# A change to a kernel

A Trainium2 kernel in Tile. Each change is traced through the code before it is run; then its result is given, and at the end why.

## The inputs

From the reference program:

~~~python
D_MODEL = 1024
BATCH = 1
SEQ = 256
DEPTH = 1
DEC_BATCH = 1
DEC_SEQ = 1024
PAST_LEN = 128
N_GROUPS = 4
D_POOL = D_MODEL
D_CONV = D_MODEL
D_FNET = D_MODEL
G_POOL = D_POOL // N_GROUPS
G_FNET = D_FNET // N_GROUPS
POOL_WINDOWS = (2, 4, 8, 16)
CONV_WIDTH = 31
CONV_PAD = CONV_WIDTH // 2
D_FF = 4 * D_MODEL
D_PLE = 256
N_BRANCH = 3
D_IN = D_POOL + 2 * D_CONV + D_FNET + N_BRANCH * D_MODEL
SPLITS = (D_POOL, D_POOL + 2 * D_CONV, D_POOL + 2 * D_CONV + D_FNET)
EPS = 1e-6
kernel_name = "hybrid_pool_conv_fourier_encoder"
_first_inputs = setup_inputs
_narrow_inputs = setup_inputs
~~~

The reference program's inputs, by name, type and shape:

~~~text
x_prompt: float32 [1, 256, 1024]
x_sample: float32 [1, 1024, 1024]
p_prompt: float32 [1, 1, 256, 256]
p_sample: float32 [1, 1, 1024, 256]
norm_mix_g: float32 [1, 1024]
w_in: float32 [1, 1024, 7168]
b_gate: float32 [1, 3072]
pool_w: float32 [1, 4, 256, 256]
pool_scale: float32 [1, 1024]
conv_w: float32 [1, 31, 1024]
conv_b: float32 [1, 1024]
conv_ln_g: float32 [1, 1024]
conv_ln_b: float32 [1, 1024]
conv_out_w: float32 [1, 1024, 1024]
fnet_w: float32 [1, 4, 256, 256]
w_o: float32 [1, 1024, 1024]
norm_ff_g: float32 [1, 1024]
w_ff1: float32 [1, 1024, 4096]
w_ff2: float32 [1, 4096, 1024]
norm_ple_g: float32 [1, 1024]
w_ple_gate: float32 [1, 1024, 1024]
w_ple_proj: float32 [1, 256, 1024]
final_norm_g: float32 [1024]
~~~

## The kernel

This version passes the check below. Parts that the changes do not touch are left out, as marked.

~~~python
from collections import deque
import numpy as np
import concourse.bass as bass
import concourse.tile as tile
from concourse import mybir
F32 = mybir.dt.float32
F32R = mybir.dt.float32r
AF = mybir.ActivationFunctionType
ALU = mybir.AluOpType
P = 128
KT = 8
S = 1024
R = 256
T = S + R
SLOT = 1288
WIDE = 1328
GAP = 15
TAPS = 31
HT = (TAPS + 1) // 2
HV = 664
HC = 648
NH = T // 2
HB = ((0, 0, 320), (512, 320, 320))
NB = ((0, 512), (512, 512), (1024, 256))
EW, OW = 642, 638
EPS = 1e-6
V_GMIX, V_GFF, V_GPLE, V_GFIN, V_BG, V_PS, V_CB, V_LG, V_LB, V_CWT = 0, 8, 16, 24, 32, 56, 64, 72, 80, 88
NV = V_CWT + KT * TAPS
NEDGE = 4 * 40
NCONST = NV + P + 10 + 1 + 4 + NEDGE
class Weights:
    def __init__(self, nc, pool, units):
        self.nc, self.pool, self.units = nc, pool, units
        self.raw, self.split = {}, {}
        self.loaded = self.prepared = self.at = 0
    def load(self, upto, parts=1):
        todo = []
        while self.loaded < min(upto, len(self.units)):
            i = self.loaded
            if self.units[i][1] is not None:
                self.raw[i] = self.pool.tile([P, 1024], F32, tag="wr", bufs=2, name=f"wr{i}")
# ... lines 42 to 50 left out
    def load_into(self, tiles):
        for t in tiles:
            self.nc.sync.dma_start(out=t[:, :1024], in_=self.units[self.loaded][1])
            self.raw[self.loaded] = t[:, :1024]
            self.loaded += 1
    def prepare_parts(self, parts):
        raw = self.raw.pop(self.prepared)
        hi, lo = self.operands()
        for c in range(0, 1024, 1024 // parts):
            cols = slice(c, c + 1024 // parts)
            self.nc.vector.tensor_copy(out=hi[:, cols], in_=raw[:, cols])
            self.nc.vector.tensor_tensor(out=lo[:, cols], in0=raw[:, cols], in1=hi[:, cols].bitcast(F32),
                                         op=ALU.subtract)
            yield
    def operands(self):
        i = self.prepared
        self.prepared += 1
        self.split[i] = tuple(self.pool.tile([P, 1024], F32R, tag=t, bufs=3, name=f"{t}{i}") for t in ("wh", "wl"))
        return self.split[i]
    def prepare(self, upto):
        nc = self.nc
        while self.prepared < min(upto, len(self.units)):
            i = self.prepared
            self.load(i + 1)
            raw = self.raw.pop(i)
            eng = self.units[i][0]
            hi, lo = self.operands()
            if eng in "dq":
                nc.vector.tensor_copy(out=hi, in_=raw)
            else:
                nc.scalar.activation(out=hi, in_=raw, func=AF.Copy)
            (nc.gpsimd if eng in "pq" else nc.vector).tensor_tensor(
                out=lo, in0=raw, in1=hi[:, :].bitcast(F32), op=ALU.subtract)
    def next(self, ahead=2, loads=3):
        i = self.at
        self.at += 1
        self.prepare(i + 1 + ahead)
        self.load(i + loads + ahead)
        return self.split.pop(i)
def trunk_tile(tc, nc, a):
    from contextlib import ExitStack
    with ExitStack() as ctx:
        _trunk(ctx, tc, nc, a)
def _trunk(ctx, tc, nc, a):
    from contextlib import ExitStack
    cp = ctx.enter_context(tc.tile_pool(name="const", bufs=1))
    wp = ctx.enter_context(tc.tile_pool(name="wts", bufs=2))
    bp = ctx.enter_context(tc.tile_pool(name="big", bufs=1))
    dp = ctx.enter_context(tc.tile_pool(name="spill", bufs=1, space=bass.MemoryType.DRAM))
    psum = {}
    def psum_pools(stack, n, **pools):
        psum.clear()
        for name, (banks, bufs) in pools.items():
            pool_ = stack.enter_context(tc.tile_pool(name=f"{name}{n}", bufs=bufs, space=bass.MemoryType.PSUM,
                                                     reuse_waits="tile"))
            psum[name] = pool_, banks
    stage_psum = ExitStack()
    psum_pools(stage_psum, 0, mm=(3, 2), sm=(1, 2))
    ctx.enter_context(tc.manual_schedule(engines={mybir.EngineType.SP}))
    dve, act, pe, pool, sp = nc.vector, nc.scalar, nc.tensor, nc.gpsimd, nc.sync
    BUFS = dict(R=16, F=8, v=2, c=2, q=2, s=3)
    count = [0]
    def slot(tag, dt=F32, name="x"):
        count[0] += 1
        cols = WIDE if tag in "vc" else SLOT
        return bp.tile([P, cols], dt, tag=tag, bufs=BUFS[tag], name=f"{name}{count[0]}")
    def spill(cols, name):
        count[0] += 1
        return dp.tile([P, cols], F32, tag=f"{name}{count[0]}", name=f"d_{name}{count[0]}")
    def psum_tile(tag):
        count[0] += 1
        pool_, banks = psum[tag]
        return pool_.tile([P, 512 * banks], F32, tag=tag, name=f"{tag}{count[0]}")
    def mm_psum():
        return psum_tile("mm")
    def sm_psum():
        return psum_tile("sm")
    def f32(ap):
        return ap.bitcast(F32)
    cst = cp.tile([P, NCONST], F32, name="cst")
    o = NV
    ident = cst[:, o:o + P]
    o += P
    mhalf = cst[:, o:o + 10]
    o += 10
    ones_col = cst[:, o:o + 1]
# ... lines 137 to 140 left out
    mean_col = cp.tile([P, 1], F32, name="mean_col")
    dve.memset(mean_col, 1.0 / 1024.0)
    def vec(base, i):
        return cst[:, base + i:base + i + 1]
    bg = deque()
    def pump(budget):
        while bg and budget > 0:
            try:
                budget -= next(bg[0])
            except StopIteration:
                bg.popleft()
    def drain():
        pump(1e9)
    def passes(ps, w, x, wc, xo, blocks, first, last, between=None, resumed=False):
        (wh, wl), (xh, xl) = w, x
        for n, (ww, xx) in enumerate(((wh, xh), (wh, xl), (wl, xh))):
            for po, xb, size in blocks:
                ins = pe.matmul(ps[:, po:po + size], ww[:, wc:wc + P], xx[:, xo + xb:xo + xb + size],
                                start=first and n == 0, stop=last and n == 2, skip_group_check=resumed)
                if between:
                    next(between, None)
        return ins
    TB = tuple((b, b, n) for b, n in NB)
    def mtile(ps, w, xs, wcs, blocks=TB, xo=0, first=True, last=True):
        for j, (x, wc) in enumerate(zip(xs, wcs)):
            passes(ps, w, x, wc, xo, blocks, first and j == 0, last and j == len(xs) - 1)
    def split(src, tag, name, cols=T, lo_tag=None, eng=dve):
        hi = slot(tag, dt=F32R, name=name + "h")
        lo = slot(lo_tag or tag, dt=F32R, name=name + "l")
        act.activation(out=hi[:, :cols], in_=src[:, :cols], func=AF.Copy)
        eng.tensor_tensor(out=lo[:, :cols], in0=src[:, :cols], in1=f32(hi[:, :cols]), op=ALU.subtract)
        return hi, lo
    def half_operand(src, tag, name, eng=dve):
        t = slot(tag, dt=F32R, name=name)
        hi, lo = t[:, :NH], t[:, NH:2 * NH]
        act.activation(out=hi, in_=src, func=AF.Copy)
        eng.tensor_tensor(out=lo, in0=src, in1=f32(hi), op=ALU.subtract)
        return hi, lo
    def by_blocks(x):
        return x.rearrange("p (b c) -> p b c", c=NH // 2)
    def half_of(ps):
        return ps[:, :1024].rearrange("p (b c) -> p b c", c=512)[:, :, :NH // 2]
    def token_rsqrt(ss, lo=0, hi=T):
        n = (hi - lo) // P
        pc = sm_psum()
        for _ in token_sums(pc, ss, lo, hi):
            pass
        return rsqrt_of(pc, n)
    def token_sums(pc, ss, lo=0, hi=T):
        for j in range((hi - lo) // P):
            pe.matmul(pc[:, j:j + 1], ss[:, lo + j * P:lo + (j + 1) * P], ones_col, start=True, stop=True)
            yield
    def rsqrt_of(pc, n):
        count[0] += 1
        c = cp.tile([P, 10], F32, tag="cmp", bufs=2, name=f"cmp{count[0]}")
        r = cp.tile([P, 10], F32, tag="cmr", bufs=2, name=f"cmr{count[0]}")
        dve.tensor_scalar(out=c[:, :n], in0=pc[:, :n], scalar1=1.0 / 1024.0, scalar2=EPS,
                          op0=ALU.mult, op1=ALU.add)
        pool.tensor_tensor(out=r[:, :n], in0=c[:, :n], in1=mhalf[:, :n], op=ALU.pow)
        return r
    def token_rows(r, dst, lo=0, hi=T, by_dma=True):
        n = (hi - lo) // P
        if by_dma:
            ps = sm_psum()
            pe.matmul(ps[:n, :P], r[:, :n], ident, start=True, stop=True)
            count[0] += 1
            rt = cp.tile([10, P], F32, tag="cmt", bufs=1, name=f"cmt{count[0]}")
            act.activation(out=rt[:n, :], in_=ps[:n, :P], func=AF.Copy)
            d = dp.tile([1, T], F32, tag=f"rt{count[0]}", name=f"d_rt{count[0]}")
            sp.dma_start(out=d[:, lo:hi].rearrange("o (j p) -> (o j) p", p=P), in_=rt[:n, :])
            sp.dma_start(out=dst[:, lo:hi], in_=d[:, lo:hi].to_broadcast([P, hi - lo]))
            return
        for j0 in range(0, n, 4):
            ps = sm_psum()
            m = min(4, n - j0)
            for j in range(m):
                pe.matmul(ps[:, j * P:(j + 1) * P], r[:, j0 + j:j0 + j + 1].to_broadcast([P, P]), ident,
                          start=True, stop=True)
            act.activation(out=dst[:, lo + j0 * P:lo + (j0 + m) * P], in_=ps[:, :m * P], func=AF.Copy)
    def token_stat(ss, dst, by_dma=True):
        token_rows(token_rsqrt(ss), dst, by_dma=by_dma)
    def stat_steps(ss, dst, k0, k1):
        r = []
        return {k0: lambda: r.append(token_rsqrt(ss)), k1: lambda: token_rows(r[0], dst)}
# ... lines 225 to 242 left out
    def row_tile(name):
        count[0] += 1
        return cp.tile([P, T], F32, tag="rb", bufs=1, name=f"{name}_{count[0]}")
    wpool = wp
    W = Weights(nc, wpool, units)
    K8 = [k * P for k in range(KT)]
    def pool_raw(b, tag):
        t = slot(tag, name="wpr")
        sp.dma_start(out=t[:, :1024], in_=a["w_pool"][b])
        return t
    PARTS = (slice(0, 512), slice(512, T)), (slice(0, T),)
# ... lines 254 to 264 left out
    F = []
    for k in range(KT):
        t = slot("F", name="xT")
        sp.dma_start(out=t[:, :T], in_=a["xT"][k])
        F.append(t)
    sp.dma_start(out=cst, in_=a["cst"])
    wpr = pool_raw(0, "s")
    W.load(4)
    rb = row_tile("rb")
    proj_d = spill(8 * T, "proj")
    ph, mw_t, mw_d, X = [], [], [], []
    ss = slot("c", name="ss")
    def square(k):
        if k == 0:
            act.activation(out=ss[:, :T], in_=F[k][:, :T], func=AF.Square)
        else:
            sq = slot("v", name="sq")
            if k == 1:
                pool.tensor_tensor(out=sq[:, :T], in0=F[k][:, :T], in1=F[k][:, :T], op=ALU.mult)
            else:
                act.activation(out=sq[:, :T], in_=F[k][:, :T], func=AF.Square)
            dve.tensor_tensor(out=ss[:, :T], in0=ss[:, :T], in1=sq[:, :T], op=ALU.add)
    def proj(ps, w, i, k, between=None):
        passes(ps, w, ph[k], k * 512 + (i % 4) * P, 0, TB, k == 0, k == 1, between)
    prj = {}
    def proj_out(i, ps):
        st = slot("R" if i < 5 else "s", name="prj")
        act.activation(out=st[:, :T], in_=ps[:, :T], func=AF.Copy)
        prj[i] = st
    def proj_spill(i):
        sp.dma_start(out=proj_d[:, i * T:(i + 1) * T], in_=prj.pop(i)[:, :T])
# ... lines 296 to 308 left out
    def channel_map_out(g, pm_, ps_):
        t = slot("cv"[g % 2], dt=F32R, name="mw")
        for src, h, l, n in ((pm_[:, :512], t[:, :512], t[:, 512:1024], 512),
                             (ps_[:4], mid[0][:4, g * 256:(g + 1) * 256], mid[1][:4, g * 256:(g + 1) * 256], 256)):
            act.activation(out=h, in_=src, func=AF.Copy)
            dve.tensor_tensor(out=l, in0=src, in1=f32(h), op=ALU.subtract)
        mw_t.append(t)
    def xn_scale(k):
        dve.scalar_tensor_tensor(out=F[k][:, :T], in0=F[k][:, :T], scalar=vec(V_GMIX, k), in1=rb,
                                 op0=ALU.mult, op1=ALU.mult)
    def pool_slots():
        return slot("R", dt=F32R, name="wph"), slot("R", dt=F32R, name="wpl")
    def pool_split(raw, hi, lo):
        dve.tensor_copy(out=hi[:, :1024], in_=raw[:, :1024])
        dve.tensor_tensor(out=lo[:, :1024], in0=raw[:, :1024], in1=f32(hi[:, :1024]), op=ALU.subtract)
# ... lines 324 to 326 left out
        ps = mm_psum()
# ... lines 328 to 351 left out
        sp.dma_start(out=pool_in[g].rearrange("p (n x) -> p n x", n=2)[:, :, cols],
                     in_=st[:, :1024].rearrange("p (n x) -> p n x", n=2))
    def map_step(g, w):
        return g, *channel_map(g, w, sm_psum(), sm_psum()[:, :256])
    xnh = []
    def xn_hi(k):
        hi = slot("R", dt=F32R, name="xnh")
        xnh.append(hi)
        return act.activation(out=hi[:, :T], in_=F[k][:, :T], func=AF.Copy)
    def xn_lo(k, eng=dve):
        lo = slot("R", dt=F32R, name="xnl")
        ins = eng.tensor_tensor(out=lo[:, :T], in0=F[k][:, :T], in1=f32(xnh[k][:, :T]), op=ALU.subtract)
        X.append((xnh[k], lo))
        return ins
    E = mybir.EngineType
    with tc.manual_schedule(engines={E.PE, E.DVE, E.Activation, E.Pool}):
# ... lines 368 to 375 left out
        for _ in steps:
# ... lines 377 to 382 left out
        pss = [mm_psum(), mm_psum()]
# ... lines 384 to 402 left out
        def proj_tile(i):
            ps = mm_psum()
            proj(ps, w, i, 0)
            proj(ps, w, i, 1)
            return ps
# ... lines 408 to 412 left out
        ps = proj_tile(4)
# ... lines 414 to 425 left out
        ps = mm_psum()
# ... lines 427 to 429 left out
        ps = mm_psum()
# ... lines 431 to 503 left out
    msp_d = dp.tile([16, 1024], F32, tag="msp", name="d_msp")
# ... lines 505 to 526 left out
    def pooled(i, u):
# ... lines 528 to 530 left out
        bufs = [slot("c", name="w1"), slot("c", name="w2")]
# ... lines 532 to 550 left out
        yield 1.8
    def pair(xs, blocks=TB, between=()):
        between = dict(between)
        ws = [W.next(), W.next(1)]
        pss = [mm_psum(), mm_psum()]
# ... lines 556 to 565 left out
    def single():
        w = W.next()
        ps = mm_psum()
        for j in range(KT):
            ins = passes(ps, w, X[j], K8[j], 0, TB, j == 0, j == KT - 1)
            if j in inside:
                with tc.issue_after(ins.ins):
                    inside.pop(j)()
        return ps
    def up_evac(i, ps):
        u = slot("v", name="up")
        for c0, c1 in ((0, 8), (1032, 1040), (1296, 1304)):
            pool.memset(u[:, c0:c1], 0.0)
        act.activation(out=u[:, 8:1032], in_=ps[:, :S], func=AF.Copy)
        act.activation(out=u[:, 1040:1296], in_=ps[:, S:T], func=AF.Copy)
        return u
    gate_d = []
    def gate(i):
        ps = single()
        st = slot("s", name="gt")
        act.activation(out=st[:, :T], in_=ps[:, :T], func=AF.Sigmoid, bias=vec(V_BG, i))
        d = spill(T, "gate")
        act.dma_start(out=d, in_=st[:, :T])
        gate_d.append(d)
    Z = []
    def zsplit(k):
        Z.append(split(F[k], "svcqFFFF"[k], "z", lo_tag="svcqFFFs"[k]))
        yield 1.4
    def fold_weights(g):
        p, m = slot("s", name="wf"), slot("s", name="wf")
        act.dma_start(out=p[:, :1024], in_=w_in[16 + 2 * g])
        act.dma_start(out=m[:, :1024], in_=w_in[17 + 2 * g])
        t = row_tile("wf")
        dve.tensor_tensor(out=t[:, :1024], in0=p[:, :1024], in1=m[:, :1024], op=ALU.add)
        yield 1.14
        dve.tensor_tensor(out=m[:, :1024], in0=p[:, :1024], in1=m[:, :1024], op=ALU.subtract)
        act.dma_start(out=folded[g], in_=t[:, :1024])
        act.dma_start(out=folded[4 + g], in_=m[:, :1024])
        yield 1.14
    fold_q = [fold(k) for k in range(KT)]
    for i, ps in enumerate(pss_u):
# ... lines 607 to 611 left out
        ps = single()
# ... lines 613 to 625 left out
    EB = ((0, 0, 322), (512, 322, 320))
    OB = ((0, 0, 320), (512, 320, 318))
    u_d = {}
    def u_evac(key, ps, blocks, cols):
# ... lines 630 to 634 left out
        if key == ("e", "sp"):
            d = dp.tile([16, EW], F32, tag="usp", name="d_usp")
# ... lines 637 to 644 left out
        ps = mm_psum()
# ... lines 646 to 650 left out
    ps = mm_psum()
# ... lines 652 to 659 left out
        ps = mm_psum()
        mtile(ps, w, Z, K8, OB, xo=EW)
        u_evac(("o", g), ps, OB, OW)
    C = [None] * 8
    lsum = []
    pair_w = cp.tile([P, KT, HT], F32, name="pair_w")
# ... lines 666 to 707 left out
    SW, waiting, free = [], deque(), []
    def swish_splits():
        while free and waiting:
            SW.append(split(C[waiting.popleft()], "R", "sw"))
            yield 1.4
    def layernorm():
        t = lsum[0]
        mu = slot("v", name="mu")
        def mean():
            for b, n in NB:
                ps = sm_psum()
                pe.matmul(ps[:, :n], mean_col.to_broadcast([P, P]), t[:, b:b + n], start=True, stop=True)
                act.activation(out=mu[:, b:b + n], in_=ps[:, :n], func=AF.Copy)
        inside[6] = mean
        yield 1e9
        ss = slot("v", name="lss")
# ... lines 724 to 734 left out
        rb = row_tile("rb")
# ... lines 736 to 774 left out
    def reload(d, tag="s", name="rl", cols=T, dt=F32):
        t = slot(tag, dt=dt, name=name)
        (pool if dt == F32R else sp).dma_start(out=t[:, :cols], in_=d)
        return t
    X = SW
    M = [None] * 8
    D = [None] * 4
    def dft_load(i, tag):
        D[i] = slot(tag, dt=F32R, name="dft")
        pool.dma_start(out=D[i], in_=a["dft"][i])
    def contribute(m, gt, product):
        if M[m] is None:
            M[m] = slot("F", name="m")
            product(M[m])
        else:
            product(gt)
            dve.tensor_tensor(out=M[m][:, :T], in0=M[m][:, :T], in1=gt[:, :T], op=ALU.add)
    def conv_out(m, ps, gt):
        contribute(m, gt, lambda d: dve.tensor_tensor(
            out=d[:, :T], in0=ps[:, :T], in1=gt[:, :T], op=ALU.mult))
    def pool_out(m, r, gt):
        contribute(m, gt, lambda d: dve.scalar_tensor_tensor(
            out=d[:, :T], in0=r[:, :T], scalar=vec(V_PS, m), in1=gt[:, :T], op0=ALU.mult, op1=ALU.mult))
    MW, UP = {}, {}
    def m_load(g):
        t = MW[g] = slot("v", dt=F32R, name="mw")
        pool.dma_start(out=t[:, :1024], in_=mw_d[g])
        pool.dma_start(out=t[:16, 1024:1280], in_=msp_d[:, g * 256:(g + 1) * 256])
    def u_load(par, g):
        UP[(par, g)] = reload(u_d[(par, g)], "c", "u" + par, 2 * (EW if par == "e" else OW), F32R)
    def usp_load():
        nonlocal usp
        usp = slot("R", dt=F32R, name="usp")
        pool.dma_start(out=usp[:16, :EW], in_=u_d[("e", "sp")])
    usp = None
    PAIRS = ((("e", 0), ("e", 128)), (("e", 256), ("e", 384)), (("e", 512), ("o", 0)),
# ... lines 811 to 833 left out
    def last_tokens(g, loc, ps):
# ... lines 835 to 845 left out
        last = loc["last"] = cp.tile([P, 8], F32, tag="last", bufs=2, name=f"last{count[0]}")
        if g == 0:
            last_evac(last, ps)
    def last_evac(last, ps):
        for ct in range(2):
            dve.tensor_tensor(
                out=last[:, 4 * ct:4 * ct + 4].rearrange("p (i s) -> p i s", i=2),
                in0=ps[:, 2 * ct:2 * ct + 2, None].to_broadcast([P, 2, 2]), in1=last_scale, op=ALU.mult)
    ungated, gated = deque(), deque()
    def gate_mult(eng):
        m, y, gt = ungated.popleft()
        eng.tensor_tensor(out=y[:, :T], in0=y[:, :T], in1=gt[:, :T], op=ALU.mult)
        gated.append((m, y))
    def gate_add():
        m, y = gated.popleft()
        dve.tensor_tensor(out=M[m][:, :T], in0=M[m][:, :T], in1=y[:, :T], op=ALU.add)
# ... lines 862 to 864 left out
        ps = mm_psum()
        def tab(i, o0, n):
            return D[i][:, o0:o0 + n], D[i + 1][:, o0:o0 + n]
        def terms(out, *ts):
            for j, (key, (hi, lo)) in enumerate(ts):
                (th, oh), (tl, ol) = loc[g][key]
                for n, (t, off, c) in enumerate(((th, oh, hi), (tl, ol, hi), (th, oh, lo))):
                    pe.matmul(out, t[:, off + ct * P:off + (ct + 1) * P], c,
                              start=j == 0 and n == 0, stop=j == len(ts) - 1 and n == 2)
# ... lines 874 to 886 left out
        be, bo = bs[:, 512 * ct:512 * ct + 256], bs[:, 512 * ct + 256:512 * ct + 512]
# ... lines 888 to 891 left out
        add = [loc[g]["last"][:, 4 * ct + n:4 * ct + n + 1] for n in range(4)]
# ... lines 893 to 908 left out
    def step_load(kind, m):
        if kind == "conv":
            return reload(gate_d[8 + m], "s", "gt")
        return reload(pooled_d[m], "vc"[m % 2], "pl"), reload(gate_d[m], "q", "gt")
# ... lines 913 to 934 left out
        ps = pss[m] if m < 2 else single()
        if m < 7:
            conv_out(m, ps, now)
    MG = [[None] * KT, [None] * KT]
    def merged_split(k, half, eng=dve):
        MG[half][k] = half_operand(M[k][:, half * NH:half * NH + NH], "R", "mg", eng)
    bs = row_tile("bs")
    with tc.manual_schedule(engines={E.PE, E.DVE, E.Activation, E.Pool}):
        for _ in first:
# ... lines 944 to 968 left out
        for _ in range(6):
# ... lines 970 to 975 left out
        for _ in range(6):
# ... lines 977 to 988 left out
    H = [None] * 8
    HALF = (slice(0, NH), slice(NH, T))
    h_d = [spill(T, "h") for _ in range(KT)]
    def half_square(ss, h, half, first):
        cols = HALF[half]
        if first:
            act.activation(out=ss[:, cols], in_=h[:, cols], func=AF.Square)
            return
        sq = slot("q", name="hsq")
        act.activation(out=sq[:, :NH], in_=h[:, cols], func=AF.Square)
        dve.tensor_tensor(out=ss[:, cols], in0=ss[:, cols], in1=sq[:, :NH], op=ALU.add)
    def residual(i, half):
        x = slot("s", name="x")
        sp.dma_start(out=x[:, :NH], in_=a["xT"][i][:, HALF[half]])
        return x
    def h_evac(i, half, ps, x):
        cols = HALF[half]
        if half == 0:
            H[i] = slot("F", name="h")
        dve.tensor_tensor(out=by_blocks(H[i][:, cols]), in0=half_of(ps), in1=by_blocks(x[:, :NH]), op=ALU.add)
        act.dma_start(out=h_d[i][:, cols], in_=H[i][:, cols])
        half_square(ss, H[i], half, i == 0)
    def normed(k, half):
        cols = HALF[half]
        dve.scalar_tensor_tensor(out=H[k][:, cols], in0=H[k][:, cols], scalar=vec(V_GFF, k), in1=rb[:, cols],
                                 op0=ALU.mult, op1=ALU.mult)
    OPS = {n: [None] * 4 for n in ("B11", "B21", "B22", "T1", "T2", "T3", "T4")}
    ss = slot("c", name="hss")
    with tc.manual_schedule(engines={E.PE}):
        for half in range(2):
            pss, ws, xs = [], [], []
            for i in range(8):
                xs.append(residual(i, half))
                if i < 2:
                    ws.append(W.next())
                    pss.append(mm_psum())
                    if i == 0:
                        continue
                    for k in range(10):
                        for n in range(2):
                            j = k - 2 * n
                            if 0 <= j < KT:
                                passes(pss[n], ws[n], MG[half][j], K8[j], 0, HB, j == 0, j == KT - 1)
                    for n in range(2):
                        h_evac(n, half, pss[n], xs[n])
                else:
                    w = W.next()
                    ps = mm_psum()
                    for j in range(KT):
                        passes(ps, w, MG[half][j], K8[j], 0, HB, j == 0, j == KT - 1)
                    h_evac(i, half, ps, xs[i])
                if half and i == 1:
                    rb = row_tile("rb")
                    r = token_rsqrt(ss, 0, NH)
                if half and i == 2:
                    token_rows(r, rb, 0, NH)
                if half and i >= 3:
                    for k in {3: (0, 4), 4: (1, 5), 5: (2, 6), 6: (3, 7)}.get(i, ()):
                        normed(k, 0)
                        OPS["B21" if k > 3 else "B11"][k % 4] = half_operand(H[k][:, HALF[0]], "R", "xn")
        stage_psum.close()
        stage_psum = ExitStack()
        psum_pools(stage_psum, 1, z=(2, 4))
        z_psum = lambda: psum_tile("z")
        t_d = {n: spill(16 * NH, n.lower()) for n in OPS}
        ring = [0]
        def weight_split(src):
            ring[0] += 1
            t = wpool.tile([P, 1024], F32R, tag=("wh", "wl")[ring[0] % 2], bufs=3, name=f"wx{ring[0]}")
            hi, lo = t[:, :512], t[:, 512:]
            act.activation(out=hi, in_=src, func=AF.Copy)
            dve.tensor_tensor(out=lo, in0=src, in1=f32(hi), op=ALU.subtract)
            return hi, lo
        def pair_raw(i):
            if i == 0:
                r = [slot("v", name="wr") for _ in range(2)]
            else:
                count[0] += 1
                r = [wpool.tile([P, 1024], F32, tag="wr", bufs=2, name=f"wr{count[0]}_{n}") for n in range(2)]
            for n in range(2):
                sp.dma_start(out=r[n][:, :1024], in_=a["w_ff1"][i + 16 * n])
            return [r[n // 2][:, (n % 2) * 512:(n % 2 + 1) * 512] for n in range(4)]
        def add(out, x, y, op=ALU.add):
            dve.tensor_tensor(out=out, in0=x, in1=y, op=op)
        def pair_weights(i):
            a11, a12, a21, a22 = pair_raw(i)
            w = {}
            def make(n):
                if n == "P1":
                    w[n] = weight_split(a11)
                elif n == "P2":
                    w[n] = weight_split(a12)
                elif n == "P5":
                    add(a21, a21, a22)
                    w[n] = weight_split(a21)
                    add(a11, a21, a11, ALU.subtract)
                    add(a21, a22, a11, ALU.subtract)
                elif n == "P6":
                    w[n] = weight_split(a11)
                elif n == "P7":
                    w[n] = weight_split(a21)
                elif n == "P3":
                    add(a12, a12, a11, ALU.subtract)
                    w[n] = weight_split(a12)
                else:
                    w[n] = weight_split(a22)
                return w[n]
            return make
        SECOND = {"P1": "B11", "P2": "B21", "P3": "B22", "P4": "T4", "P5": "T1", "P6": "T2", "P7": "T3"}
        OPEN = ("P1", "P2", "P5")
        sequence = [(int(s[1]), "P" + s[0]) for s in "10 20 11 21 50 60 51 70 61 30 71 40 31 41".split()]
        sequence += [(i, n) for i in range(2, 16) for n in ("P1", "P5", "P6", "P2", "P7", "P3", "P4")]
        makers, made = {}, deque()
        prepared = 0
        def prepare(upto):
            nonlocal prepared
            while prepared < min(upto, len(sequence)):
                i, n = sequence[prepared]
                if i not in makers:
                    makers[i] = pair_weights(i)
                made.append(makers[i](n))
                prepared += 1
        Z, S_, out_x, out_y = {}, {}, {}, {}
        def square_relu(out, x):
            dve.scalar_tensor_tensor(out=out, in0=x, scalar=0.0, in1=x, op0=ALU.max, op1=ALU.mult)
        def keep(n, i, x):
            sp.dma_start(out=t_d[n][:, i * NH:(i + 1) * NH], in_=x)
        def evacuate(i, n):
            z = Z[i, "P5" if n in ("P5", "P3") else "P2" if n == "P2" else "P1"]
            if n == "P1":
                out_x[i] = slot("s", name="hx")
                act.activation(out=by_blocks(out_x[i][:, :NH]), in_=half_of(z), func=AF.Copy)
            elif n == "P2":
                x = out_x[i][:, :NH]
                add(by_blocks(x), half_of(z), by_blocks(x))
                square_relu(x, x)
                keep("B11", i, x)
            elif n == "P5":
                out_y[i] = slot("q" if i % 2 else "s", name="hy")
                act.activation(out=by_blocks(out_y[i][:, :NH]), in_=half_of(z), func=AF.Copy)
            elif n == "P6":
                act.activation(out=by_blocks(out_x[i][:, NH:T]), in_=half_of(z), func=AF.Copy)
            elif n == "P7":
                y = out_y[i][:, :NH]
                add(by_blocks(y), half_of(z), by_blocks(y))
                square_relu(y, y)
                keep("B22", i, y)
            elif n == "P3":
                x = out_x[i][:, NH:T]
                add(by_blocks(x), half_of(z), by_blocks(x))
                square_relu(x, x)
            else:
                b11, b12, b22, b21 = (t[:, c] for t in (out_x[i], out_y[i]) for c in HALF)
                act.activation(out=by_blocks(b21), in_=half_of(z), func=AF.Relu)
                act.activation(out=b21, in_=b21, func=AF.Square)
                t = slot("F", name="ht")
                t1, t2 = t[:, :NH], t[:, NH:T]
                add(t1, b12, b11, ALU.subtract)
                keep("T1", i, t1)
                add(b12, b22, b12, ALU.subtract)
                keep("T3", i, b12)
                add(t2, b22, t1, ALU.subtract)
                keep("T2", i, t2)
                keep("B21", i, b21)
                add(b11, b21, t2, ALU.subtract)
                keep("T4", i, b11)
        def product(i, n, w, between=()):
            if n in OPEN:
                Z[i, n] = z_psum()
            z = Z[i, "P5" if n in ("P5", "P3") else "P2" if n == "P2" else "P1"]
            for k in range(4):
                passes(z, w, OPS[SECOND[n]][k], k * P, 0, HB, n in OPEN and k == 0, k == 3, resumed=n not in OPEN)
                if k in between:
                    between[k]()
            evacuate(i, n)
        def second_sums():
            nonlocal stat_ps, r
            stat_ps = z_psum()
            for _ in token_sums(stat_ps, ss, NH, T):
                pass
            r = rsqrt_of(stat_ps, 5)
        def second_rows():
            for j in range(5):
                c = 512 + j * P if j < 4 else P
                pe.matmul(stat_ps[:, c:c + P], r[:, j:j + 1].to_broadcast([P, P]), ident, start=True, stop=True)
            act.activation(out=rb[:, NH:NH + 512], in_=stat_ps[:, 512:1024], func=AF.Copy)
            act.activation(out=rb[:, NH + 512:T], in_=stat_ps[:, P:2 * P], func=AF.Copy)
            q = [(H[k][:, :NH], H[k][:, NH:T], H[k + 4][:, :NH], H[k + 4][:, NH:T]) for k in range(4)]
            for k in range(4):
                normed(k, 1)
                b11, b12, b21, b22 = q[k]
                add(b11, b12, b11, ALU.subtract)
                OPS["T1"][k] = half_operand(b11, "R", "xn")
            for k in range(4):
                normed(k + 4, 1)
                b11, b12, b21, b22 = q[k]
                add(b11, b22, b11, ALU.subtract)
                OPS["T2"][k] = half_operand(b11, "R", "xn")
            for k in range(4):
                b11, b12, b21, b22 = q[k]
                add(b12, b22, b12, ALU.subtract)
                OPS["T3"][k] = half_operand(b12, "v" if k < 2 else "c", "xn")
                add(b21, b21, b11, ALU.subtract)
            for k in range(4):
                OPS["B22"][k] = half_operand(q[k][3], "F", "xn")
            for k in range(4):
                OPS["T4"][k] = half_operand(q[k][2], "F" if k else "q", "xn")
        stat_ps = None
        AHEAD = 5
        for at, (i, n) in enumerate(sequence):
            prepare(at + 1 + AHEAD)
            hooks = {0: {3: second_sums}, 1: {2: second_rows}}.get(at, {})
            product(i, n, made.popleft(), hooks)
        SUMS = (("P1", "B11", 0, 0), ("P6", "T2", 0, 1), ("P7", "T3", 1, 1), ("P4", "T4", 1, 0),
                ("P2", "B21", 0, 0), ("P5", "T1", 1, 1), ("P3", "B22", 0, 1))
        S2, S3 = {}, {}
        steps2 = [(p, tp) for p in range(7) for tp in range(8)]
        def block(i, j, tp, t=None):
            if t is None:
                count[0] += 1
                t = wpool.tile([P, 1024], F32, tag="wr", bufs=2, name=f"wr{count[0]}")
            sp.dma_start(out=t, in_=a["w_ff2"][(i * 2 + j) * 8 + tp])
            return t
        raws2, ops2 = deque(), deque()
        def load2(n):
            p, tp = steps2[n]
            name, second = SUMS[p][:2]
            raw = {}
            raw["t"] = slot("s", name="tr")
            sp.dma_start(out=raw["t"][:, :T], in_=t_d[second][:, tp * T:(tp + 1) * T])
            if name == "P1":
                raw["a"] = block(0, 0, tp)
                S3[tp] = block(1, 0, tp, slot("R", name="s3")[:, :1024])
            elif name != "P7":
                raw["a"] = block(*{"P6": (1, 1), "P4": (1, 1), "P2": (0, 1), "P5": (0, 0), "P3": (0, 1)}[name], tp)
            raws2.append(raw)
        def prepare2(n):
            p, tp = steps2[n]
            name = SUMS[p][0]
            raw = raws2.popleft()
            x = [half_operand(raw["t"][:, c], "vc"[n % 2], "tx") for c in HALF]
            w = raw.get("a")
            if name == "P1":
                add(S3[tp], w, S3[tp], ALU.subtract)
            elif name == "P6":
                t = S2[tp] = slot("R", name="s2")[:, :1024]
                add(t, w, S3[tp], ALU.subtract)
                w = t
            elif name == "P7":
                w = S3.pop(tp)
            elif name == "P5":
                add(w, S2[tp], w)
            elif name == "P3":
                add(w, w, S2.pop(tp), ALU.subtract)
            count[0] += 1
            hi, lo = (wpool.tile([P, 1024], F32R, tag=t, bufs=3, name=f"{t}f{count[0]}") for t in ("wh", "wl"))
            act.activation(out=hi, in_=w, func=AF.Copy)
            dve.tensor_tensor(out=lo, in0=w, in1=f32(hi), op=ALU.subtract)
            ops2.append((x, (hi, lo)))
        loaded2 = prepared2 = 0
        ss = row_tile("hss")
        XP = [[None] * KT, [None] * KT]
        def scaled_half(k, half):
            t = slot("R", dt=F32R, name="hp")
            hi, lo = t[:, :NH], t[:, NH:T]
            h, g = H[k][:, HALF[half]], vec(V_GPLE, k)
            act.activation(out=hi, in_=h, func=AF.Copy, scale=g)
            dve.scalar_tensor_tensor(out=lo, in0=h, scalar=g, in1=f32(hi), op0=ALU.mult, op1=ALU.subtract)
            XP[half][k] = hi, lo
        for n, (p, tp) in enumerate(steps2):
            name, _, oh, th = SUMS[p]
            while loaded2 < min(n + 3, len(steps2)):
                load2(loaded2)
                loaded2 += 1
            while prepared2 < min(n + 2, len(steps2)):
                prepare2(prepared2)
                prepared2 += 1
            if p == 0 and 1 < tp < 6:
                for k in (2 * tp - 4, 2 * tp - 3):
                    H[k] = slot("F", name="h")
                    sp.dma_start(out=H[k][:, :T], in_=h_d[k])
            x, w = ops2.popleft()
            if tp == 0 and name in OPEN:
                Z = [z_psum() for _ in range(4)]
            for m in range(4):
                for t in range(2):
                    passes(Z[m], w, x[t], t * 512 + m * P, 0, HB, tp == 0 and t == 0 and name in OPEN,
                           tp == 7 and t == 1, resumed=name not in OPEN)
                if tp == 7:
                    h = by_blocks(H[4 * oh + m][:, HALF[th]])
                    add(h, half_of(Z[m]), h)
                    if name in ("P2", "P5", "P3"):
                        half_square(ss, H[4 * oh + m], th, m == 0 and name != "P3")
            if p == 4 and tp == 7:
                for k in range(4, KT):
                    half_square(ss, H[k], 0, False)
            if p == 5 and tp < 4:
                scaled_half(tp, 0)
                scaled_half(4 + tp, 0)
            if p == 6 and tp < 4:
                scaled_half(4 + tp, 1)
        for k in range(4):
            scaled_half(k, 1)
        stage_psum.close()
    psum_pools(ctx, 2, mm=(3, 2), sm=(1, 2))
    units = [("q", a["w_gate"][i]) for i in (0, 1, 2, 3, 4, 5, 6, 7, 0, 1)]
    W = Weights(nc, wpool, units + [("p", a["w_gate"][i]) for i in range(2, 7)])
# ... lines 1296 to 1298 left out
    def gate_product(ps, w, blocks):
        for k in range(KT):
            for n, (wn, xn) in enumerate(((0, 0), (0, 1), (1, 0))):
                for po, half, xo, size in blocks:
                    pe.matmul(ps[:, po:po + size], w[wn][:, K8[k]:K8[k] + P], XP[half][k][xn][:, xo:xo + size],
                              start=k == 0 and n == 0, stop=k == KT - 1 and n == 2)
    def first_gate(i, ps, pj, blocks, lo, hi):
        t = slot("s", name="pg")
        for po, half, xo, m in blocks:
# ... lines 1308 to 1327 left out
    rb = row_tile("rb")
    started = set()
    A_, B_ = ((0, 0, 0, 320), (512, 0, 320, 320)), ((1024, 1, 0, S - NH),)
# ... lines 1331 to 1340 left out
        ps = mm_psum()
# ... lines 1342 to 1355 left out
    with tc.manual_schedule(engines={E.PE, E.DVE, E.Activation, E.Pool}):
# ... lines 1357 to 1361 left out
        pss = {}
        def quarter(t, n):
            return t[:, (n % 4) * R:(n % 4 + 1) * R]
        def gate_a(n):
            t = quarter(tk, n)
            dve.tensor_tensor(out=t, in0=pss[n][:, :R], in1=rb2[:, S:T], op=ALU.mult)
            act.activation(out=t, in_=t, func=AF.Sigmoid)
        def gate_b(n):
            i = order[n]
            t = quarter(tk, n)
            h = H[i][:, S:T]
            dve.tensor_tensor(out=t, in0=t, in1=quarter(pj2[i // 4], i), op=ALU.mult)
            dve.tensor_tensor(out=h, in0=h, in1=t, op=ALU.add)
        def gate_c(n, eng, between=lambda: None):
            i = order[n]
            h = H[i][:, S:T]
            sq = wk[:, (1 + n % 4) * R:(2 + n % 4) * R] if n else fs2
            act.activation(out=sq, in_=h, func=AF.Square)
            between()
            if n:
                eng.tensor_tensor(out=fs2, in0=fs2, in1=sq, op=ALU.add)
            act.activation(out=quarter(hy[i // 4], i), in_=h, func=AF.Copy, scale=vec(V_GFIN, i))
        def out_first(i, eng):
            y = H[i][:, :S]
            if eng is dve:
                dve.scalar_tensor_tensor(out=y, in0=y, scalar=vec(V_GFIN, i), in1=rb[:, :S],
                                         op0=ALU.mult, op1=ALU.mult)
            else:
                eng.tensor_tensor(out=y, in0=y, in1=rb[:, :S], op=ALU.mult)
            sp.dma_start(out=a["yT"][i][:, :S], in_=y)
# ... lines 1392 to 1434 left out
        token_rows(r, rb, S, T, by_dma=False)
# ... lines 1436 to 1439 left out
def _round12(x):
    m, e = np.frexp(x.astype(np.float32).astype(np.float64))
    return np.ldexp(np.round(m * 4096.0) / 4096.0, e).astype(np.float32)
# ... lines 1443 to 1446 left out
    def put(i, o, v):
        t[i, :, o:o + v.shape[1]] = v
# ... lines 1449 to 1484 left out
        def factor(size, t):
            cnt = min(t + h - 1, size - 1) - max(t - h, 0) + 1
            return win / cnt
# ... lines 1488 to 1495 left out
    def unit(w, m):
        return w.reshape(KT, P, m, P).transpose(2, 1, 0, 3).reshape(m, P, KT * P)
# ... lines 1498 to 1521 left out
    def cols_of(v, n):
        return v.reshape(n, P).T
# ... lines 1524 to 1533 left out
def kernel(**inputs):
    import concourse.bacc as bacc
    from concourse.bass_utils import run_bass_kernel_spmd
    arrays = _layout({k: np.asarray(v) for k, v in inputs.items()})
    nc = bacc.Bacc("TRN2", target_bir_lowering=False, num_devices=1)
    aps = {k: nc.dram_tensor(f"in_{k}", v.shape, F32, kind="ExternalInput").ap() for k, v in arrays.items()}
    aps["yT"] = nc.dram_tensor("out_yT", (KT, P, T), F32, kind="ExternalOutput").ap()
    with tile.TileContext(nc) as tc:
        trunk_tile(tc, nc, aps)
    res = run_bass_kernel_spmd(nc, [{f"in_{k}": v for k, v in arrays.items()}], core_ids=[0])
    y = res.results[0]["out_yT"].reshape(1024, T)
    return (np.ascontiguousarray(y[:, S:].T).reshape(1, R, 1024), np.ascontiguousarray(y[:, :S].T).reshape(1, S, 1024))
~~~

## The check

Each version is built for the chip and then run in the instruction-level simulator with its race detector on. The run must end, and the outputs must be finite and agree with the reference within bounds. A version can fail by a data race, a semaphore race, a deadlock, NaN or inf, wrong values, a read of memory that it has not written, or a refusal by the build. The simulator fills memory that was never written with NaN and refuses most reads of bytes that still belong to an earlier tile. Tile gives a tile its slot at its first write; tiles of one tag take their slots in the order in which the code first writes them, while other ready work may be reordered; a deadlock over slots is found when the kernel is built.

## Change 1, to the kernel above

~~~diff
--- before.py
+++ after.py
@@ -124,7 +124,7 @@
     def mm_psum():
         return psum_tile("mm")
     def sm_psum():
-        return psum_tile("sm")
+        return psum_tile("sm" if "sm" in psum else "z")
     def f32(ap):
         return ap.bitcast(F32)
     cst = cp.tile([P, NCONST], F32, name="cst")
@@ -1013,43 +1013,32 @@
         dve.scalar_tensor_tensor(out=H[k][:, cols], in0=H[k][:, cols], scalar=vec(V_GFF, k), in1=rb[:, cols],
                                  op0=ALU.mult, op1=ALU.mult)
     OPS = {n: [None] * 4 for n in ("B11", "B21", "B22", "T1", "T2", "T3", "T4")}
+    stage_psum.close()
+    stage_psum = ExitStack()
+    psum_pools(stage_psum, 1, z=(2, 4))
+    z_psum = lambda: psum_tile("z")
     ss = slot("c", name="hss")
+    def out_tile(i, half, x, w):
+        ps = z_psum()
+        for j in range(KT):
+            passes(ps, w, MG[half][j], K8[j], 0, HB, j == 0, j == KT - 1)
+        h_evac(i, half, ps, x)
     with tc.manual_schedule(engines={E.PE}):
-        for half in range(2):
-            pss, ws, xs = [], [], []
-            for i in range(8):
-                xs.append(residual(i, half))
-                if i < 2:
-                    ws.append(W.next())
-                    pss.append(mm_psum())
-                    if i == 0:
-                        continue
-                    for k in range(10):
-                        for n in range(2):
-                            j = k - 2 * n
-                            if 0 <= j < KT:
-                                passes(pss[n], ws[n], MG[half][j], K8[j], 0, HB, j == 0, j == KT - 1)
-                    for n in range(2):
-                        h_evac(n, half, pss[n], xs[n])
-                else:
-                    w = W.next()
-                    ps = mm_psum()
-                    for j in range(KT):
-                        passes(ps, w, MG[half][j], K8[j], 0, HB, j == 0, j == KT - 1)
-                    h_evac(i, half, ps, xs[i])
-                if half and i == 1:
-                    rb = row_tile("rb")
-                    r = token_rsqrt(ss, 0, NH)
-                if half and i == 2:
-                    token_rows(r, rb, 0, NH)
-                if half and i >= 3:
-                    for k in {3: (0, 4), 4: (1, 5), 5: (2, 6), 6: (3, 7)}.get(i, ()):
-                        normed(k, 0)
-                        OPS["B21" if k > 3 else "B11"][k % 4] = half_operand(H[k][:, HALF[0]], "R", "xn")
-        stage_psum.close()
-        stage_psum = ExitStack()
-        psum_pools(stage_psum, 1, z=(2, 4))
-        z_psum = lambda: psum_tile("z")
+        xs = [residual(i, 0) for i in range(3)]
+        ws = [W.next(2 - i) for i in range(3)]
+        pss = [z_psum() for _ in range(3)]
+        for k in range(KT + 4):
+            for n in range(3):
+                j = k - 2 * n
+                if 0 <= j < KT:
+                    passes(pss[n], ws[n], MG[0][j], K8[j], 0, HB, j == 0, j == KT - 1)
+            if k - 7 in (0, 2, 4):
+                n = (k - 7) // 2
+                h_evac(n, 0, pss[n], xs[n])
+        for i in range(3, KT):
+            x = residual(i, 0)
+            out_tile(i, 0, x, W.next())
+    with tc.manual_schedule(engines={E.PE, E.DVE, E.Activation, E.Pool}):
         t_d = {n: spill(16 * NH, n.lower()) for n in OPS}
         ring = [0]
         def weight_split(src):
@@ -1096,7 +1085,7 @@
             return make
         SECOND = {"P1": "B11", "P2": "B21", "P3": "B22", "P4": "T4", "P5": "T1", "P6": "T2", "P7": "T3"}
         OPEN = ("P1", "P2", "P5")
-        sequence = [(int(s[1]), "P" + s[0]) for s in "10 20 11 21 50 60 51 70 61 30 71 40 31 41".split()]
+        sequence = [(int(s[1]), "P" + s[0]) for s in "10 20 11 21 50 51 60 61 70 71 30 40 31 41".split()]
         sequence += [(i, n) for i in range(2, 16) for n in ("P1", "P5", "P6", "P2", "P7", "P3", "P4")]
         makers, made = {}, deque()
         prepared = 0
@@ -1160,45 +1149,6 @@
                 passes(z, w, OPS[SECOND[n]][k], k * P, 0, HB, n in OPEN and k == 0, k == 3, resumed=n not in OPEN)
                 if k in between:
                     between[k]()
-            evacuate(i, n)
-        def second_sums():
-            nonlocal stat_ps, r
-            stat_ps = z_psum()
-            for _ in token_sums(stat_ps, ss, NH, T):
-                pass
-            r = rsqrt_of(stat_ps, 5)
-        def second_rows():
-            for j in range(5):
-                c = 512 + j * P if j < 4 else P
-                pe.matmul(stat_ps[:, c:c + P], r[:, j:j + 1].to_broadcast([P, P]), ident, start=True, stop=True)
-            act.activation(out=rb[:, NH:NH + 512], in_=stat_ps[:, 512:1024], func=AF.Copy)
-            act.activation(out=rb[:, NH + 512:T], in_=stat_ps[:, P:2 * P], func=AF.Copy)
-            q = [(H[k][:, :NH], H[k][:, NH:T], H[k + 4][:, :NH], H[k + 4][:, NH:T]) for k in range(4)]
-            for k in range(4):
-                normed(k, 1)
-                b11, b12, b21, b22 = q[k]
-                add(b11, b12, b11, ALU.subtract)
-                OPS["T1"][k] = half_operand(b11, "R", "xn")
-            for k in range(4):
-                normed(k + 4, 1)
-                b11, b12, b21, b22 = q[k]
-                add(b11, b22, b11, ALU.subtract)
-                OPS["T2"][k] = half_operand(b11, "R", "xn")
-            for k in range(4):
-                b11, b12, b21, b22 = q[k]
-                add(b12, b22, b12, ALU.subtract)
-                OPS["T3"][k] = half_operand(b12, "v" if k < 2 else "c", "xn")
-                add(b21, b21, b11, ALU.subtract)
-            for k in range(4):
-                OPS["B22"][k] = half_operand(q[k][3], "F", "xn")
-            for k in range(4):
-                OPS["T4"][k] = half_operand(q[k][2], "F" if k else "q", "xn")
-        stat_ps = None
-        AHEAD = 5
-        for at, (i, n) in enumerate(sequence):
-            prepare(at + 1 + AHEAD)
-            hooks = {0: {3: second_sums}, 1: {2: second_rows}}.get(at, {})
-            product(i, n, made.popleft(), hooks)
         SUMS = (("P1", "B11", 0, 0), ("P6", "T2", 0, 1), ("P7", "T3", 1, 1), ("P4", "T4", 1, 0),
                 ("P2", "B21", 0, 0), ("P5", "T1", 1, 1), ("P3", "B22", 0, 1))
         S2, S3 = {}, {}
@@ -1246,6 +1196,88 @@
             dve.tensor_tensor(out=lo, in0=w, in1=f32(hi), op=ALU.subtract)
             ops2.append((x, (hi, lo)))
         loaded2 = prepared2 = 0
+        def ahead2(loads, preparations):
+            nonlocal loaded2, prepared2
+            while loaded2 < min(loads, len(steps2)):
+                load2(loaded2)
+                loaded2 += 1
+            while prepared2 < min(preparations, len(steps2)):
+                prepare2(prepared2)
+                prepared2 += 1
+        def second_scale(k):
+            h = H[k][:, HALF[1]]
+            act.activation(out=h, in_=h, func=AF.Copy, scale=vec(V_GFF, k))
+        for i in range(KT):
+            x = residual(i, 1)
+            out_tile(i, 1, x, W.next())
+            if i == 0:
+                rb = row_tile("rb")
+                r = token_rsqrt(ss, 0, NH)
+            if i == 1:
+                token_rows(r, rb, 0, NH)
+            for k in {2: (0, 4), 3: (1, 5), 4: (2, 6), 5: (3, 7)}.get(i, ()):
+                normed(k, 0)
+                OPS["B21" if k > 3 else "B11"][k % 4] = half_operand(H[k][:, HALF[0]], "R", "xn")
+            if 4 < i < 7:
+                prepare(2 * i - 8)
+            if 4 < i:
+                second_scale(i - 1)
+        prepare(6)
+        stat_ps = z_psum()
+        def second_sums():
+            nonlocal r
+            for _ in token_sums(stat_ps, ss, NH, T):
+                pass
+            r = rsqrt_of(stat_ps, 5)
+        def second_rows():
+            for j in range(5):
+                c = 512 + j * P if j < 4 else P
+                pe.matmul(stat_ps[:, c:c + P], r[:, j:j + 1].to_broadcast([P, P]), ident, start=True, stop=True)
+            act.activation(out=rb[:, NH:NH + 512], in_=stat_ps[:, 512:1024], func=AF.Copy)
+            act.activation(out=rb[:, NH + 512:T], in_=stat_ps[:, P:2 * P], func=AF.Copy)
+            for k in range(4, KT):
+                h = H[k][:, HALF[1]]
+                pool.tensor_tensor(out=h, in0=h, in1=rb[:, HALF[1]], op=ALU.mult)
+        def operand(name, k):
+            b11, b12, b21, b22 = (h[:, c] for h in (H[k], H[k + 4]) for c in HALF)
+            if name == "T1":
+                normed(k, 1)
+                add(b11, b12, b11, ALU.subtract)
+                OPS[name][k] = half_operand(b11, "R", "xn")
+            elif name == "T2":
+                add(b11, b22, b11, ALU.subtract)
+                OPS[name][k] = half_operand(b11, "R", "xn")
+            elif name == "T3":
+                add(b12, b22, b12, ALU.subtract)
+                OPS[name][k] = half_operand(b12, "v" if k > 1 else "c", "xn")
+                add(b21, b21, b11, ALU.subtract)
+            elif name == "B22":
+                OPS[name][k] = half_operand(b22, "F", "xn")
+            else:
+                OPS[name][k] = half_operand(b21, "F" if k else "q", "xn")
+        behind = {0: (evacuate, 6), 1: ("T1 0", "T1 1", evacuate, "T1 2"), 2: (evacuate, "T1 3"),
+                  3: (evacuate, 8, "T2 0", "T2 1", "T2 2", "T2 3"), 4: (evacuate, 11, "T3 0", "T3 1"),
+                  5: (evacuate, 12, "T3 2", "T3 3"), 6: (evacuate, "B22 0", "B22 1", "B22 2", "B22 3"),
+                  7: (evacuate, 13, "T4 0", "T4 1", "T4 2", "T4 3")}
+        for at, (i, n) in enumerate(sequence):
+            product(i, n, made.popleft(), {0: {3: second_sums}, 1: {2: second_rows}}.get(at, {}))
+            left = len(sequence) - at
+            if left == 5:
+                ahead2(2, 0)
+            if left == 1:
+                ahead2(3, 2)
+            for step in behind.get(at, (evacuate, at + 6)):
+                if step is evacuate:
+                    evacuate(i, n)
+                elif isinstance(step, int):
+                    prepare(step)
+                else:
+                    name, k = step.split()
+                    operand(name, int(k))
+            if at == 0:
+                second_scale(7)
+            if left == 2:
+                ahead2(3, 1)
         ss = row_tile("hss")
         XP = [[None] * KT, [None] * KT]
         def scaled_half(k, half):
@@ -1257,16 +1289,11 @@
             XP[half][k] = hi, lo
         for n, (p, tp) in enumerate(steps2):
             name, _, oh, th = SUMS[p]
-            while loaded2 < min(n + 3, len(steps2)):
-                load2(loaded2)
-                loaded2 += 1
-            while prepared2 < min(n + 2, len(steps2)):
-                prepare2(prepared2)
-                prepared2 += 1
-            if p == 0 and 1 < tp < 6:
-                for k in (2 * tp - 4, 2 * tp - 3):
-                    H[k] = slot("F", name="h")
-                    sp.dma_start(out=H[k][:, :T], in_=h_d[k])
+            ahead2(n + 3, n + 2)
+            if p < 2 and 1 < tp < 6:
+                k = 4 * p + tp - 2
+                H[k] = slot("F", name="h")
+                sp.dma_start(out=H[k][:, :T], in_=h_d[k])
             x, w = ops2.popleft()
             if tp == 0 and name in OPEN:
                 Z = [z_psum() for _ in range(4)]
~~~

### Trace

1. Hunks in order.
 - `sm_psum` picks tag "z" when "sm" is absent.
 - The z pool (2 banks, 4 bufs) opens before the output product. The first half becomes a three-way interleave; the second half moves into a block in manual order for PE, DVE, ACT and Pool.
 - `sequence` is reordered for pairs 0 and 1.
 - `product` no longer evacuates; `second_sums`, `second_rows` and the operand building move.
 - New: `ahead2`, `second_scale`, the second-half loop, `operand`, `behind`. Tags touched include R, F, s, q, v, c, wr, wh, wl, z.
 - In the last phase, loads go through `ahead2` and H is reloaded one tile per step.

2. Names. `psum` is cleared and refilled, so it holds {mm, sm}, then {z}, then {mm, sm}; "z" is chosen only in the middle. `ss` and `r` exist in `_trunk`: `r = token_rsqrt(ss, 0, NH)` binds `r` before `second_sums` rebinds it by `nonlocal`. `loaded2 = prepared2 = 0` precedes `ahead2`. `load2` and `prepare2` are defined above their first call. Nothing is unbound.

3. First half. `range(KT + 4)` gives k = 0..11, j = k-2n. Tile 0 ends at k=7, tile 1 at 9, tile 2 at 11; `h_evac` fires at k-7 = 0, 2, 4, after each last product. Three z tiles of two banks fit four slots. The three residuals fill "s" (3).
 `W.next(2 - i)` prepares up to u+3 on all three calls, so three wh and three wl are held, their bufs. `W.load` reaches u+5: raws u+3 and u+4, the two wr slots. `W.next()` for tile 3 prepares behind products already issued.

4. Second half: does `prepare(2)` at i=5 find wh/wl slots? If the output weights end the list (its build is left out; there are sixteen `next` calls before and after), tile 13's call prepares 13, 14 and 15. `weight_split` then takes one wl and one wh, freed by `out_tile(5)` just issued. At i=6 `prepare(4)` takes those of 14, and `prepare(6)` those of 15. Raw pair 0 goes to "v" and pair 1 to "wr", whose last W raw was consumed at i=5. Every wait points to an earlier instruction.

5. rb and statistics. At i=0 `token_sums` reads `ss[:, :NH]`, complete after half 0; at i=1 `token_rows` writes `rb[:, :NH]` by DMA through a DRAM row; `normed(k, 0)` begins at i=2. Half-1 squares touch other columns of `ss`. The SP loads ahead of the row DMAs wait only on earlier reads. B11 and B21 take eight R slots from MG[0], finished in half 0; MG[1] keeps the other eight.

6. Scaling of half 1. Does h_d receive scaled values? `h_evac` issues the store and the square before `second_scale(i - 1)` of the next trip, and Tile tracks the overwrite. k=4,5,6 run in the loop, k=7 after at=0. `second_rows` at at=1 then multiplies H[4..7] by rb on Pool, SBUF operands only. H[0..3] get both factors from `normed(k, 1)`. Each tile is scaled exactly once.

7. z slots. First writes: (0,P1), stat_ps (hook at at=0, k=3), (0,P2), (1,P1), then (1,P2) as a fifth, which needs stat_ps or (0,P2) released. `second_rows` copies stat_ps at at=1, and evacuation of (0,P2) is issued then too. At at=5 the live tiles are P1 and P5 of pairs 0 and 1: four. (2,P1) at at=14 follows (0,P3) and (0,P4).
 Accumulation: P6, P7 and P4 continue in the P1 banks and P3 in the P5 banks without start. The PSUM page of the Trainium skill warns that a second start in one bank clears the bits of an open group; here each z tile has its own two banks. Per pair the order stays 1,2,5,6,7,3,4, and `evacuate` still reads P1+P6 before P7 is added.

8. Weights under `behind`: weight n reuses the slot of n-6.
 - After at=3, `prepare(8)` makes 6, 7 (products 0, 1 issued).
 - After at=4, up to 11 makes 8, 9, 10 (products 2, 3, 4).
 - After at=5, 11 reuses 5; after at=7, 12 reuses 6; at=8 makes 13.
 - From at=8, `at + 6` keeps five ahead.
 Product at=6 finds weights up to 10. The in-place sums in `pair_weights` see the same per-pair order. Pair 2's raws come at at=9, after weight 13 freed pair 1's.

9. Operands against in-order engines. T1 is ready by at=2 for product 4; T2 at 3 for product 6; T3 at 4 and 5 for product 8; B22 at 6 for 10; T4 at 7 for 11.
 "v" is the narrow point: pair 0's raws occupy both slots. T3 2 and 3 take "v" at at=5, after `prepare(12)` made weight 11, the last read of `a22`; weight 10 already read `a12`. Had T3 0 and 1 used "v" at at=4, weight 11 would have stood behind the waiting ACT; they use "c", where `ss` was last read at at=0.
 T1 and T2 take MG[1]'s eight R slots. B22 takes F from H[0..3], whose last read is T3. T4 0 goes to q; T4 1..3 then take F from H[4..6], each freed by the operand before it. H[7]'s slot is left for `ht`. The subtractions match the removed ones term for term, and each b11 is overwritten after the split that reads it.

10. "s" and "q": out_x[0], out_x[1] and out_y[0] fill three s. out_y[1] and T4 0 fill q. out_x[2] waits for (0,P4) and its stores, issued earlier.

11. Early loads. At left=5 (P6 of 15) all weights are made, so wr is free behind their splits. out_x[15] holds one s, and the stores of pair 14 free two, for tr0 and tr1. S3 takes R slots of B11, T1 or T2, all finished with. t_d columns 0..2T came from pairs 0..3.
 At left=2, `ahead2(3, 1)` loads tr2 with s full: tr0, tr1, out_x[15]. Does SP block for ever? out_x[15] is released only after stores behind tr2 on SP. But `prepare2(0)` reads tr0 and raw 0 on ACT and DVE and needs no later SP instruction; its "v" slots were freed by P7 at left=3 and a wh and a wl are free. It releases both the s and the wr slot that tr2 needs. The suspicion closes on `raw = raws2.popleft()` and the splits of `raw["t"]`.
 At left=1 `prepare2(1)` takes "c", also freed by P7, and then P4's evacuation and stores proceed.

12. H reload: p=0 brings k=0..3 at tp 2..5, used first at p=0, tp=7 with oh=0. p=1 brings 4..7, used first at p=2 with oh=1. Nothing is read before its load, and the eight F slots suffice.

13. Weighing: the riskiest new access is the tr2 load into a full "s" on the in-order SP queue, closed by `prepare2(0)` freeing tr0. Second is T3 in "v", closed by `prepare(12)` before `"T3 2"`. No fault was found in the printed lines. What remains is the left-out end of the weight list and the surroundings of the earlier psum close. The forecast is a pass.

Verdict before the run: it passes the check (chance of passing: 86 in 100).

### Result

The version passed the check.

## Why change 1 passed

A near version deadlocked:

~~~text
DeadlockException: Deadlock detected!
Tile xn636_9015 (needed by I-9016, InstActivation from kernel.py::176) is waiting for a slot of tag 'v' of pool 'big' (bufs=2); all of that tag's slots are held by wr607_8633, wr608_8634.
If the tiles on a line above must be live at the same time, raise bufs= for their tag or give some of them another tag.
  line 1569, in kernel: with tile.TileContext(nc) as tc:
~~~

From that version to this one:

~~~diff
--- before.py
+++ after.py
@@ -1086,5 +1086,5 @@
         SECOND = {"P1": "B11", "P2": "B21", "P3": "B22", "P4": "T4", "P5": "T1", "P6": "T2", "P7": "T3"}
         OPEN = ("P1", "P2", "P5")
-        sequence = [(int(s[1]), "P" + s[0]) for s in "10 20 11 21 50 51 60 61 70 71 30 31 40 41".split()]
+        sequence = [(int(s[1]), "P" + s[0]) for s in "10 20 11 21 50 51 60 61 70 71 30 40 31 41".split()]
         sequence += [(i, n) for i in range(2, 16) for n in ("P1", "P5", "P6", "P2", "P7", "P3", "P4")]
         makers, made = {}, deque()
@@ -1250,15 +1250,14 @@
             elif name == "T3":
                 add(b12, b22, b12, ALU.subtract)
-                OPS[name][k] = half_operand(b12, "v" if k < 2 else "c", "xn")
+                OPS[name][k] = half_operand(b12, "v" if k > 1 else "c", "xn")
+                add(b21, b21, b11, ALU.subtract)
             elif name == "B22":
                 OPS[name][k] = half_operand(b22, "F", "xn")
             else:
-                add(b21, b21, b11, ALU.subtract)
                 OPS[name][k] = half_operand(b21, "F" if k else "q", "xn")
         behind = {0: (evacuate, 6), 1: ("T1 0", "T1 1", evacuate, "T1 2"), 2: (evacuate, "T1 3"),
-                  3: (evacuate, 8, "T2 0", "T2 1", "T2 2", "T2 3"), 4: (evacuate, 9),
-                  5: (evacuate, 10, "T3 0", "T3 1", "T3 2", "T3 3"),
-                  6: (evacuate, 11, "B22 0", "B22 1", "B22 2", "B22 3"),
-                  7: (evacuate, 12, "T4 0", "T4 1", "T4 2", "T4 3")}
+                  3: (evacuate, 8, "T2 0", "T2 1", "T2 2", "T2 3"), 4: (evacuate, 11, "T3 0", "T3 1"),
+                  5: (evacuate, 12, "T3 2", "T3 3"), 6: (evacuate, "B22 0", "B22 1", "B22 2", "B22 3"),
+                  7: (evacuate, 13, "T4 0", "T4 1", "T4 2", "T4 3")}
         for at, (i, n) in enumerate(sequence):
             product(i, n, made.popleft(), {0: {3: second_sums}, 1: {2: second_rows}}.get(at, {}))
~~~

The tightest place is tag "v" with `bufs=2`. `pair_raw(0)` puts pair 0's raw weights there, and two T3 operands need the same slots. The first raw is released by the weight for (0,P3), which reads a12. The second is released by (0,P4), which reads a22.

In this version those are weights 10 and 11. `5: (evacuate, 12, "T3 2", "T3 3")` prepares up to 12 before the first T3 operand asks for "v", and `"v" if k > 1 else "c"` sends T3 0 and T3 1 to "c". Weight 11 reuses the slot of weight 5, whose product is already issued at at=5.

The near version put (0,P4) at index 12 and wrote `5: (evacuate, 10, "T3 0", ...)` with `"v" if k < 2`. Only weights 0 to 9 existed, so the last reads of both raws, of a12 and of a22, were still to come. The message says the same: xn636_9015 waits for 'v', held by wr607_8633 and wr608_8634. Counting the tile names on from wr608 makes it T3 0. The block orders ACT by hand, so the splits that would release the raws stood behind the waiting activation.

The near version also had `add(b21, b21, b11, ALU.subtract)` in T4, so H[0..3] were still to be read when B22 asked for "F". That would likely be a second deadlock; not run alone.

On a chip. No chip run of this version is shown, and a pass in the simulator leaves that open.

The trace in hindsight. Step 9 decided it: it named "v" as the narrow point, gave weights 10 and 11 as the last readers of a12 and a22, and placed `prepare(12)` before `"T3 2"`. It also gave the H[0..3] release at T3.

Step 4 is false at "tile 13's call prepares 13, 14 and 15": with `W.next()` the calls for tiles 11 and 12 prepare 13 and 14, so that call adds only 15. Three weights are held either way, so its conclusion stands. Step 8 is false at "Product at=6 finds weights up to 10": `prepare(12)` after at=5 has already made weight 11, as the same step says, so the product finds more than it needs. Step 7's order 1,2,5,6,7,3,4 is that of pairs 0 and 1 only; pairs 2 to 15 keep 1,5,6,2,7,3,4, which the change leaves alone.

Step 4 rested on the left-out end of the output weight list. The pass settles that doubt, and the one in step 11 about tr2 on the SP queue, for the build and the simulator.

To carry over. When operand building is interleaved with weight preparation on manually ordered engines, check for each operand in a shared tag that the last reader of the slot's old tile is issued earlier, counting weight indices against the sequence order.
